# A change to a kernel

A Trainium2 kernel in Tile. Each change is traced through the code before it is run; then its result is given, and at the end why.

## The inputs

From the reference program:

~~~python
D_MODEL = 1024
BATCH = 1
SEQ = 256
DEPTH = 1
D_MIX = D_MODEL
D_MLSTM = D_MIX // 2
D_S5 = D_MIX - D_MLSTM
MLSTM_HEADS = 4
MLSTM_HEAD_DIM = D_MLSTM // MLSTM_HEADS
MLSTM_CHUNK = 64
CONV_WIDTH = 4
S5_GROUP_CH = 16
S5_GROUPS = D_S5 // S5_GROUP_CH
S5_STATE = 64
D_IN_PROJ = 4 * D_MLSTM + 2 * MLSTM_HEADS + D_S5
N_EXPERT_GROUPS = 4
EXPERTS_PER_GROUP = 8
N_EXPERTS = N_EXPERT_GROUPS * EXPERTS_PER_GROUP
TOP_K_IN_GROUP = 2
D_EXPERT = 512
EPS = 1e-6
LAMBDA_RE_MAX = -1e-4
kernel_name = "hymba_mlstm_s5_hiermoe_block"
~~~

The reference program's inputs, by name, type and shape:

~~~text
x: float32 [1, 256, 1024]
norm_mix_g: float32 [1, 1024]
w_in: float32 [1, 1024, 2568]
conv_w: float32 [1, 4, 1024]
conv_b: float32 [1, 1024]
i_bias: float32 [1, 4]
f_bias: float32 [1, 4]
mlstm_norm_g: float32 [1, 512]
s5_lambda_re: float32 [1, 32, 64]
s5_lambda_im: float32 [1, 32, 64]
s5_log_dt: float32 [1, 32]
s5_b_re: float32 [1, 32, 64, 16]
s5_b_im: float32 [1, 32, 64, 16]
s5_c_re: float32 [1, 32, 16, 64]
s5_c_im: float32 [1, 32, 16, 64]
s5_d: float32 [1, 32, 16]
s5_glu_w: float32 [1, 32, 16, 32]
s5_glu_b: float32 [1, 32, 32]
w_out: float32 [1, 1024, 1024]
norm_ffn_g: float32 [1, 1024]
router_group_w: float32 [1, 1024, 4]
router_group_b: float32 [1, 4]
router_expert_w: float32 [1, 1024, 32]
router_expert_b: float32 [1, 32]
expert_w_gate: float32 [1, 32, 1024, 512]
expert_w_up: float32 [1, 32, 1024, 512]
expert_w_down: float32 [1, 32, 512, 1024]
norm_final_g: float32 [1024]
~~~

## The kernel

This version passes the check below. Parts that the changes do not touch are left out, as marked.

~~~python
import math
from contextlib import ExitStack
import concourse.bass as bass
import concourse.tile as tile
from concourse import mybir
from concourse.masks import make_identity
from concourse._compat import with_exitstack
F32 = mybir.dt.float32
F32R = mybir.dt.float32r
BF16 = mybir.dt.bfloat16
U32 = mybir.dt.uint32
I32 = mybir.dt.int32
AF = mybir.ActivationFunctionType
OP = mybir.AluOpType
AX = mybir.AxisListType
P = 128
D = 1024
EPS = 1e-6
PLACES = 64
NEG = -1.0e30
MAGIC = 1.5 * 2.0 ** 23
TWO_PI = 2.0 * math.pi
PI_A = 6.28125
PI_B = 0.0019350051879882812
PI_C = TWO_PI - PI_A - PI_B
SAFE_2PI = 6.2831845
MOST = 2.0 ** 31 - 128
SAFE_PI = 3.1415925
def cuts(t, *sizes, start=0):
    out, at = [], start
    for s in sizes:
        s = s if isinstance(s, tuple) else (s,)
        n = math.prod(s)
        v = t[:, at:at + n]
        if len(s) > 1:
            names = "abcd"[: len(s)]
            v = v.rearrange(f"p ({' '.join(names)}) -> p {' '.join(names)}", **dict(zip(names, s)))
        out.append(v)
        at += n
    assert at <= t.shape[1], (at, t.shape)
    return out
def fr(ap, *dims):
    return bass.AP(tensor=ap.tensor, offset=ap.offset, ap=[list(ap.ap[0])] + [list(d) for d in dims])
def mixed(large, small, every=1, count=1):
    small = iter(small)
    for i, _ in enumerate(large):
        if (i + 1) % every == 0:
            for _ in range(count):
                next(small, None)
    run(small)
def run(steps):
    for _ in steps:
        pass
@with_exitstack
def tile_hymba(ctx, tc, x, norm_mix_g, w_in, conv_w, conv_b, i_bias, f_bias, mlstm_norm_g,
# ... lines 56 to 58 left out
    V, A, G, T, SP = nc.vector, nc.scalar, nc.gpsimd, nc.tensor, nc.sync
    TT, TS, STT, ACT = V.tensor_tensor, V.tensor_scalar, V.scalar_tensor_tensor, A.activation
    MM, TR = T.matmul, T.transpose
    ctx.enter_context(tc.manual_schedule())
    ctx.enter_context(nc.allow_non_contiguous_dma(reason="small parameters"))
    pool = ctx.enter_context(tc.tile_pool(name="sb", bufs=1))
    pp = ctx.enter_context(tc.tile_pool(name="ps", bufs=1, space=bass.MemoryType.PSUM))
    serial = [0]
    def half(i, dt=F32):
        serial[0] += 1
        return pool.tile([P, 2048], dt, tag=f"half{i}", name=f"half{i}_{serial[0]}")
    xall = pool.tile([P, 3072], F32, name="xs")
    xs = cuts(xall, (2, 1024))[0]
    xp = cuts(xall.bitcast(BF16), (3, 2, 1024))[0]
    Y = pool.tile([P, 2, 512], F32R, name="Y")
    Sc = pool.tile([P, 2, 128], F32R, name="Sc")
    mw = pool.tile([P, 3840], F32, name="mw")
    ident = pool.tile([P, P], F32, name="ident")
    cst = pool.tile([P, 1584], F32, name="cst")
    PS = pp.tile([P, 8, 512], F32, name="psum")
    (g1, g2, gbias, mask8, mask2, dl16, dlt4, half_pi, neg_half, one, idx, ssq, en, rd, sq, sc, mgh, hb) = cuts(
        cst, 8, 8, 1, 8, 2, 16, 4, 1, 8, 1, 128, 2, (2, 4), (2, 4), (2, 4), (2, 4), 4, 4)
    (lg, gm, tv, msk, m12, rk, wt, el, es, pen, gw, w1, w2, r2, s2, cnt) = cuts(
        cst, (2, 40), (2, 8), (2, 8), (2, 32), (2, 2, 32), (2, 32), (2, 32), (2, 32), (2, 4), (2, 4), 2, 2, 2, 2, 2, 2,
        start=228)
    tri, ones, cap, rbias, rw, rTB, ldt0, sh, wp = cuts(
        cst, 128, 128, 128, 40, (8, 40), 80, 2, (2, 2), 2, start=752)
    oh = cuts(cst.bitcast(BF16), (2, 4, 64), start=2 * 1176)[0]
    rpt = cuts(cst.bitcast(BF16), (2, 3), start=2 * 1496)[0]
    rtmp, rp = cuts(cst, 2, 2, start=1500)
    ru = pool.tile([P, 2, 2, 8], U32, name="ru")
    cnti = pool.tile([P, 8], I32, name="cnti")
    RO = (14, 16, 18, 11, 10, 4, 19, 15, 7, 17, 20, 21, 12, 8, 22, 1, 6, 0, 2, 3, 9, 13, 5)
    NP = len(RO)
# ... lines 93 to 96 left out
    def fetch(upto):
        for n in range(len(place), min(upto, 192)):
# ... lines 99 to 105 left out
            elif pr < 15:
                w = cuts(w, (2, 1024))[0]
                parts = [(w, w_down[0, 2 * pr + e].rearrange("(p c) n -> p c n", c=4)[:, 2 * q:2 * q + 2])]
            else:
                src = w_down[0, es].rearrange("e (p c) n -> p e c n", c=4)
                if h < 3:
                    w = cuts(w, (2, 4, 256))[0]
                    parts = [(w[:, e], src[:, e, :, 256 * h:256 * h + 256]) for e in range(2)]
                else:
                    w = cuts(w, (2, 2, 4, 128))[0]
                    parts = [(w[:, k, e], src[:, e, :, 768 + 128 * k:896 + 128 * k])
# ... lines 117 to 134 left out
    def load_w(g, tags, parts=1):
        for j in range(2):
            w = cuts(half(tags[j]), (4, 512))[0]
            for i in range(parts):
                n = 4 // parts
                SP.dma_start(w[:, n * i:n * i + n, :],
                             wv[:, 4 * j + n * i:4 * j + n * i + n, wcol[g]:wcol[g] + 512])
            for i in range(2):
                raw[g, 2 * j + i] = w[:, 2 * i:2 * i + 2].rearrange("p c n -> p (c n)")
    def load_wo(k, tag):
        w = cuts(half(tag), (2, 1024))[0]
        SP.dma_start(w, wo[:, k:k + 2, :])
        for i in range(2):
            raw["w", k + i] = w[:, i]
    make_identity(nc, ident)
    A.dma_start(xs[:, 1, :], xv[1])
    A.dma_start(rowsA[0:16, 0:2], log_dt[0].rearrange("(r g) -> r g", g=2))
    A.dma_start(rowsA[16:32, :], lam_re[0].rearrange("(r g) n -> r (g n)", g=2))
    SP.dma_start(xs[:, 0, :], xv[0])
    SP.dma_start(rowsA[32:48, :], lam_im[0].rearrange("(r g) n -> r (g n)", g=2))
    A.dma_start(g1, norm_mix_g[0].rearrange("(p c) -> p c", c=8))
# ... lines 156 to 159 left out
    G.affine_select(mask8, mask8, pattern=[[-16, 8]], base=0, channel_multiplier=1, compare_op=OP.is_ge, fill=0.0)
    G.affine_select(mask8, mask8, pattern=[[16, 8]], base=15, channel_multiplier=-1, compare_op=OP.is_ge, fill=0.0)
# ... lines 162 to 172 left out
    SP.dma_start(gbias[32:36, :], i_bias[0].rearrange("(h o) -> h o", o=1))
    SP.dma_start(rowsB[0:32, :], conv_w[0].rearrange("w (t c) -> w t c", c=P))
    gb = glu_b[0].rearrange("(t g) (k c) -> k t g c", g=8, k=2)
    for k in range(2):
        SP.dma_start(rowsB[32 + 4 * k:36 + 4 * k, :].rearrange("t (g c) -> t g c", g=8), gb[k])
    SP.dma_start(rowsB[40:48, :], conv_b[0].rearrange("(t c) -> t c", c=P))
    SP.dma_start(rowsB[48:52, :], mlstm_norm_g[0].rearrange("(t c) -> t c", c=P))
    SP.dma_start(rowsB[52:68, 0:32], s5_d[0].rearrange("(r g) h -> r (g h)", g=2))
    SP.dma_start(rowsB[68:76, :], norm_ffn_g[0].rearrange("(t c) -> t c", c=P))
    load_w("v", (9, 6))
    V.memset(half_pi, math.pi / 2)
    V.memset(neg_half, -0.5)
    V.memset(one, 1.0)
    Bp = [cuts(half(10 + i), (16, 4, 2, 16))[0] for i in range(2)]
    for i in range(2):
        G.memset(Bp[i], 0.0)
    TT(dl16[0:32, :], ident[0:32, 0:16], ident[0:32, 16:32], OP.add)
    V.tensor_copy(dlt4[0:32, :], ident[0:32, 0:4])
    V.tensor_copy(dlt4[32:64, :], ident[32:64, 32:36])
    TT(mask2, mask8[:, 0:2], mask8[:, 2:4], OP.add)
    TT(mask2, mask2, mask8[:, 4:6], OP.add)
    TT(mask2, mask2, mask8[:, 6:8], OP.add)
    def rpow(dst, src, scale, n):
        G.tensor_scalar(dst, src, scale, EPS, OP.mult, OP.add)
        G.tensor_tensor(dst, dst, neg_half[:, 0:n], OP.pow)
    for _ in range(8):
        MM(PS[:, 0, 0:128], ident, ident, start=True, stop=True)
    XB = (2, 3, 6, 7)
    xT = [PS[:, XB[c // 2], 256 * (c % 2):256 * (c % 2) + 256] for c in range(8)]
    scr = cuts(half(13), (2, 1024))[0]
    rB, dg = cuts(mw, 256, (2, 128), start=1032)
    h32 = cuts(half(20), (8, 2, 128))[0]
    flat = lambda t, c: t[:, c].rearrange("p b t -> p (b t)")
    STT(scr[:, 0, :], xs[:, 0, :], 1.0 / D, xs[:, 0, :], OP.mult, OP.mult, accum_out=ssq[:, 0:1])
    V.tensor_copy(ldt0[0:16], rowsA[0:16, 0:2])
    V.tensor_copy(rowsA[0:16, :].rearrange("p (g n) -> p g n", g=2), fr(ldt0[0:16], (1, 2), (0, 64)))
    for b in range(2):
        for c in range(8):
            TR(xT[c][:, 128 * b:128 * b + 128], xs[:, b, c::8], ident)
    TR(PS[:, 4, 0:48], rowsA[0:48, :], ident[0:48, 0:48])
    for _ in range(2):
        MM(PS[:, 0, 0:128], ident, ident, start=True, stop=True)
    STT(scr[:, 0, 0:512], xs[:, 1, 0:512], 1.0 / D, xs[:, 1, 0:512], OP.mult, OP.mult, accum_out=sh[:, 1, 0:1])
    ACT(scr[:, 1, 0:512], xs[:, 1, 512:], AF.Square, scale=1.0 / 32, accum_out=sh[:, 1, 1:2])
    rpow(ssq[:, 0:1], ssq[:, 0:1], 1.0, 1)
    G.tensor_scalar(ssq[:, 1:2], sh[:, 1, 0:1], sh[:, 1, 1:2], EPS, OP.add, OP.add)
    G.tensor_tensor(ssq[:, 1:2], ssq[:, 1:2], neg_half[:, 0:1], OP.pow)
    p = dict(zip(["dt", "lr", "lrdt", "mag", "th", "n", "r", "ab", "sin", "cos", "f", "hi", "lo", "den", "am1",
                  "cr", "ci", "t1", "t2", "rho4"], [spar[:, i] for i in range(20)]))
    V.tensor_copy(rT, PS[:, 4, 0:48])
    ldt, lre, lim = rT[:, 0:16], rT[:, 16:32], rT[:, 32:48]
    ACT(p["dt"], ldt, AF.Exp)
    TS(p["lr"], lre, -1e-4, None, OP.min)
    for b in range(2):
        TS(dg[:, b], ident, ssq[:, b:b + 1], None, OP.mult)
        MM(PS[:, 5, 128 * b:128 * b + 128], ones, dg[:, b], start=True, stop=True, skip_group_check=True)
    for _ in range(3):
        MM(PS[:, 0, 0:128], ident, ident, start=True, stop=True)
    TT(p["lrdt"], p["lr"], p["dt"], OP.mult)
    TT(p["th"], lim, p["dt"], OP.mult)
    V.tensor_copy(rB, PS[:, 5, 0:256])
    for c in range(8):
        STT(flat(h32, c), xT[c], g1[:, c:c + 1], rB, OP.mult, OP.mult)
    G.iota(idx, pattern=[[1, 128]], base=0, channel_multiplier=0, allow_small_or_imprecise_dtypes=True)
    G.memset(La[0:36], 0.0)
    G.memset(La[0:4], 1.0)
    G.memset(R[0:36], 0.0)
    G.memset(cap, 0.0)
    G.affine_select(cap, cap, pattern=[[1, 128]], base=0, channel_multiplier=-1, compare_op=OP.is_ge, fill=NEG)
    G.memset(rw, 0.0)
    G.memset(rbias, NEG)
    Tz = cuts(half(16), (16, 4, 2, 16))[0]
    G.memset(Tz, 0.0)
    SP.dma_start(rw[:, :, 0:4], rg_w[0].rearrange("(k p) n -> p k n", p=P))
    SP.dma_start(rw[:, :, 8:40], re_w[0].rearrange("(k p) n -> p k n", p=P))
    SP.dma_start(rbias[:, 0:4], bass.AP(tensor=rg_b.tensor, offset=rg_b.offset, ap=[[0, P], [1, 4]]))
    SP.dma_start(rbias[:, 8:40], bass.AP(tensor=re_b.tensor, offset=re_b.offset, ap=[[0, P], [1, 32]]))
    SP.dma_start(g2, norm_ffn_g[0].rearrange("(p c) -> p c", c=8))
    SP.dma_start(gw0, glu_w[0].rearrange("(t g) h c -> (g h) t c", g=8))
    load_w("k", (8, 22))
    hH, hL = [cuts(half(4 + i, F32R), (8, 2, 128))[0] for i in range(2)]
    def rnd(e, dst, src, scale=1.0, magic=MAGIC):
        e.tensor_scalar(dst, src, scale, magic, OP.mult, OP.add)
        e.tensor_scalar(dst, dst, 1.0, -magic, OP.mult, OP.add)
    def cmul(dr, di, xr, xi, yr, yi, t1, t2):
        TT(t1, xr, yr, OP.mult)
        TT(t2, xi, yi, OP.mult)
        TT(dr, t1, t2, OP.subtract)
        TT(t1, xr, yi, OP.mult)
        TT(t2, xi, yr, OP.mult)
        TT(di, t1, t2, OP.add)
    ACT(p["mag"], p["lrdt"], AF.Exp)
    ACT(p["rho4"], p["lrdt"], AF.Exp, scale=4.0)
    U4, rho = cuts(half(18), (16, 64), (16, 64))
    b64 = lambda ap: fr(ap, (1, 16), (0, 64))
    ACT(rho, b64(p["rho4"]), AF.Copy)
    ACT(R[32:36], fr(dlt4[32:36], (0, 2), (1, 4), (0, 128)), AF.Copy)
    rnd(V, p["n"], p["th"], 1.0 / TWO_PI)
    STT(p["r"], p["n"], -PI_A, p["th"], OP.mult, OP.add)
    STT(p["r"], p["n"], -PI_B, p["r"], OP.mult, OP.add)
    STT(p["r"], p["n"], -PI_C, p["r"], OP.mult, OP.add)
    TS(p["r"], p["r"], SAFE_PI, -SAFE_PI, OP.min, OP.max)
    STT(p["ab"], p["r"], -1.0, p["r"], OP.mult, OP.max)
    ACT(p["sin"], p["r"], AF.Sin)
    ACT(p["cos"], p["ab"], AF.Sin, scale=-1.0, bias=half_pi)
    for q in range(2):
        A.copy(hH[:, 4 * q:4 * q + 4], h32[:, 4 * q:4 * q + 4])
    TT(p["t1"], p["lr"], p["lr"], OP.mult)
    TT(p["t2"], lim, lim, OP.mult)
# ... lines 282 to 286 left out
    TT(Apw[:, 1, 1, :], p["mag"], p["sin"], OP.mult)
    TS(p["am1"], Apw[:, 0, 1, :], -1.0, None, OP.add)
    TT(p["t1"], p["am1"], p["lr"], OP.mult)
    TT(p["t2"], Apw[:, 1, 1, :], lim, OP.mult)
# ... lines 291 to 302 left out
    def powers(e, dst, X, first, flip, i, t0, t1):
# ... lines 304 to 308 left out
        xI = fr(X[:, 1], (0, n), (16, 16), (1, 16))
        at = slice(4 - n, 4)
        e.tensor_tensor(t0[:, at], aR, xI if i else xR, OP.mult)
        e.tensor_tensor(t1[:, at], aI, xR if i else xI, OP.mult)
        e.tensor_tensor(t0[:, at], t0[:, at], t1[:, at], OP.add if i else OP.subtract)
        yield
        for g in range(2):
            pr = slice(64 * g, 64 * g + 64)
            if n < 4:
                ACT(dst[pr, :, 0, g, :], X[pr, i], AF.Copy)
            ACT(dst[pr, :, at, g, :].rearrange("p r k h -> p k r h"), t0[pr, at], AF.Copy,
                scale=-1.0 if i and flip else 1.0)
        yield
    t00, t01 = cuts(half(21), (4, 16, 16), (4, 16, 16))
    t10, t11 = cuts(half(7), (4, 16, 16), (4, 16, 16))
    pb = [powers(V, Bp[0], Bb, 0, False, 0, t00, t01), powers(V, Bp[1], Bb, 0, False, 1, t10, t11)]
    for g in pb:
        run(g)
    TS(p["f"], p["r"], 4.0 / TWO_PI, None, OP.mult)
    rnd(V, p["n"], p["f"])
    TT(p["f"], p["f"], p["n"], OP.subtract)
# ... lines 330 to 334 left out
    def angles():
        G.memset(ta[:, :, 0:1], 0)
        for k in range(6):
            n = 2 ** k
            G.tensor_tensor(ta[:, :, n:2 * n], ta[:, :, 0:n], fr(fold[k % 2], (1, 16), (0, n)), OP.add)
            if k < 5:
                G.tensor_tensor(fold[(k + 1) % 2], fold[k % 2], fold[k % 2], OP.add)
    pieces = [(g, i) for g in "o" for i in range(4)] + [("w", k) for k in (4, 5, 6, 7, 0, 1, 2, 3)]
    ROUNDED = (2, 9, 8, 1, 0, 3)
    RESTS = (3, 19, 22, 6, 2, 9)
    ready = {}
    made, rests = [], []
    def prep(upto, es=(G, G)):
        for n in range(len(ready), upto):
            i = n % 2
            if i == 0:
                made[:] = cuts(half(ROUNDED[n // 2], F32R), 1024, 1024)
                rests[:] = cuts(half(RESTS[n // 2], F32R), 1024, 1024)
            w = raw[pieces[n]]
            A.copy(made[i], w)
            es[i].tensor_tensor(rests[i], w, made[i].bitcast(F32), OP.subtract)
            ready[pieces[n]] = made[i], rests[i]
    def proj32T(g, bk):
        for c in range(8):
            w = raw[g, c // 2]
            for m in range(4):
                at = 512 * (c % 2) + 128 * m
                MM(PS[:, bk + m // 2, 256 * (m % 2):256 * (m % 2) + 256], w[:, at:at + 128], flat(h32, c),
                   start=c == 0 and m % 2 == 0, stop=c == 7, skip_group_check=True)
            yield
    def proj32N(g, bks):
        for c in range(8):
            for b in range(2):
                MM(PS[:, bks[b], :], h32[:, c, b], raw[g, c // 2][:, 512 * (c % 2):512 * (c % 2) + 512],
                   start=c == 0, stop=c == 7, skip_group_check=True)
            yield
    def projN(g, bks, i):
        wh, wl = ready[g, i]
        for cc in range(2):
            c = 2 * i + cc
            ns = slice(512 * cc, 512 * cc + 512)
            for b in range(2):
                o = PS[:, bks[b], :]
                MM(o, hH[:, c, b], wh[:, ns], start=c == 0, stop=False, skip_group_check=True)
                yield
                MM(o, hH[:, c, b], wl[:, ns], start=False, stop=False, skip_group_check=True)
                yield
                MM(o, hL[:, c, b], wh[:, ns], start=False, stop=c == 7, skip_group_check=True)
                yield
    qs = proj32T("q", 2)
    run(proj32T("u", 0))
    for c in range(8):
        MM(PS[0:36, 4, 0:256], wg[:, c], flat(h32, c), start=c == 0, stop=c == 7)
    for i, cn in enumerate((cnr, cni)):
        for t in range(4):
            TR(PS[:, 6 + i, 128 * t:128 * t + 128], cn[:, t, :], ident)
    for a, copy in enumerate((V.tensor_copy, A.copy)):
        for k in range(4):
            for q in range(4):
                copy(U4[32 * k:32 * k + 32, 8 * a + q:8 * a + 8:4, :],
                     PS[32 * q:32 * q + 32, a, :].rearrange("p (m c k) -> p m c k", m=2, k=4)[:, :, :, 3 - k])
    angles()
# ... lines 397 to 399 left out
    for i in range(2):
        for g in range(2):
            pr = slice(64 * g, 64 * g + 64)
            A.copy(CT[pr, i].rearrange("p (t q) h -> p t q h", t=4),
                   PS[pr, 6 + i, :].rearrange("p (t q g h) -> p g t q h", t=4, q=4, g=2)[:, g])
    ACT(Gt[0:36], PS[0:36, 4, 0:256], AF.Identity, bias=gbias[0:36, 0:1])
# ... lines 406 to 409 left out
    def transposeB(i):
        dst = (BTr, BTi)[i]
        for t in range(4):
            bk = (6, 7, 4, 5)[t]
            for r in range(4):
                TR(PS[:, bk, 128 * r:128 * r + 128], Bp[i][:, 4 * t + r].rearrange("p k g h -> p (k g h)"), ident)
                yield
            src = PS[:, bk, :].rearrange("p (r s) -> p r s", r=4)
            (A.copy if t == 3 else V.tensor_copy)(dst[:, 4 * t:4 * t + 4, :], src)
    def kernelK():
        for t in range(4):
            for q in range(4):
                r = 4 * t + q
                for i, cf in enumerate((smA[:, 688 + 512:], smA[:, 176:])):
                    MM(PS[32 * q:32 * q + 32, 0, 128 * t:128 * t + 128], cf[:, 16 * r:16 * r + 32],
                       Bp[i][:, r].rearrange("p k g h -> p (k g h)"), start=i == 0, stop=i == 1,
                       skip_group_check=True, tile_position=(0, 32 * q))
                    yield
    K4 = PS[:, 1, :].rearrange("p (t q h) -> p (t q) h", t=4, q=4)[:, :, 0:16]
    def transposeK():
        for t in range(4):
            TR(PS[:, 1, 128 * t:128 * t + 128], K4T[:, 128 * t:128 * t + 128], ident)
            yield
    Vr = PS[:, 6:8, :].rearrange("p a (r c) -> p (a r) c", c=64)
    Vi = PS[:, 4:6, :].rearrange("p a (r c) -> p (a r) c", c=64)
    def inputs_to_states():
        for r in range(16):
            MM(Vr[:, r, :], BTr[:, r, :], U4[:, r, :], start=True, stop=True, skip_group_check=True)
            yield
            MM(Vi[:, r, :], BTi[:, r, :], U4[:, r, :], start=True, stop=True, skip_group_check=True)
            yield
    def conv(gi, bk):
        ms = [(m, 4 * gi + m, PS[:, bk + m // 2, 256 * (m % 2):256 * (m % 2) + 256]) for m in range(4)]
        for m, i, src in ms:
            ACT(pre[:, m], src, AF.Identity, scale=cw[:, 3, i:i + 1], bias=cb[:, i:i + 1])
        yield
        for m, i, src in ms:
            for s in range(1, 4):
                STT(pre[:, m, s:], src[:, 0:256 - s], cw[:, 3 - s, i:i + 1], pre[:, m, s:], OP.mult, OP.add)
            yield
        for m, i, src in ms:
            ACT(qk[:, i], pre[:, m], AF.Silu)
        yield
    TS(nci, CT[:, 1], -1.0, None, OP.mult)
    STT(Bc[0:4], Gt[0:4], -1.0, Gt[0:4], OP.mult, OP.max)
    for _ in range(4):
        next(qs)
    ACT(sinT, ta, AF.Sin, scale=SAFE_2PI * 2.0 ** -32)
    ACT(tb, ta, AF.Abs, scale=2.0 ** -32)
    ACT(cosT, tb, AF.Sin, scale=-SAFE_2PI, bias=half_pi)
    V.memset(rho[:, :, 0:1], 0.0)
    load_w("o", (19, 21))
    for i in range(2):
        run(transposeB(i))
    run(inputs_to_states())
    ACT(Bc[0:4], Bc[0:4], AF.Exp, scale=-1.0)
    ACT(Bc[0:4], Bc[0:4], AF.Ln, bias=one[0:4, 0:1])
    STT(Mx[0:4], Gt[0:4], 0.0, Bc[0:4], OP.min, OP.subtract)
    V.tensor_tensor_scan(Bc[0:4], fr(one[0:4], (0, 256)), Mx[0:4], 0.0, OP.mult, OP.add)
    V.tensor_copy(mr[32:36], Bc[0:4])
    TT(La[32:36], Gt[32:36], mr[32:36], OP.subtract)
    V.tensor_tensor_scan(Mx[32:36], fr(one[32:36], (0, 256)), La[32:36], 0.0, OP.mult, OP.max)
    TT(mr[32:36], mr[32:36], Mx[32:36], OP.add)
    TS(Mx[0:4], Mx[32:36], -1.0, None, OP.mult)
    TT(R[0:4], fr(Mx[0:4], (128, 2), (0, 4), (1, 128)), fr(dlt4[0:4], (0, 2), (1, 4), (0, 128)), OP.mult)
    run(kernelK())
    A.copy(K4T, PS[:, 0, :])
    TR(PS[:, 1, 0:76], rowsB[0:76, :], ident[0:76, 0:76])
    A.copy(rTB[:, 0:76], PS[:, 1, 0:76])
    next(qs)
    run(transposeK())
    run(qs)
    tt = cuts(half(12), (3, 8, 64))[0]
    zr, zi = cuts(half(13), (16, 64), (16, 64))
    fl = lambda ap: ap.rearrange("p r c -> p (r c)")
    def rotate(n):
        rs = slice(8 * n, 8 * n + 8)
        cT, sT, z, w = [t[:, rs] for t in (cosT, sinT, zr, zi)]
        a, b, c = [tt[:, i] for i in range(3)]
        TT(a, Vr[:, rs], cT, OP.mult)
        TT(b, Vi[:, rs], sT, OP.mult)
        TT(c, Vi[:, rs], cT, OP.mult)
        TT(w, Vr[:, rs], sT, OP.mult)
        TT(z, a, b, OP.add)
        TT(w, c, w, OP.subtract)
        for t in (z, w):
            V.tensor_tensor_scan(fl(t), fl(rho[:, rs]), fl(t), 0.0, OP.mult, OP.add)
        TT(a, z, cT, OP.mult)
        TT(b, w, sT, OP.mult)
        TT(c, z, sT, OP.mult)
        TT(z[:, :, 1:64], a[:, :, 0:63], b[:, :, 0:63], OP.subtract)
        TT(a, w, cT, OP.mult)
        TT(w[:, :, 1:64], a[:, :, 0:63], c[:, :, 0:63], OP.add)
        for t in (z, w):
            V.memset(t[:, :, 0:1], 0.0)
    rotate(0)
    TT(dd[0:32], fr(dsk[0:32], (1, 16), (0, 16)), fr(dl16[0:32], (0, 16), (1, 16)), OP.mult)
    TT(KX, fr(K4, (32, 16), (0, 2), (1, 16)), fr(mask2, (0, 16), (1, 2), (0, 16)), OP.mult)
    TT(dd2[0:32], fr(dd[0:32], (16, 16), (0, 2), (1, 16)), fr(mask2[0:32], (0, 16), (1, 2), (0, 16)), OP.mult)
    TT(KX[0:32], KX[0:32], dd2[0:32], OP.add)
    cv = conv(0, 2)
    qk = cuts(half(7), (8, 256))[0]
    next(cv)
    for j, a, b, n in ((0, 0, 96, 32), (1, 0, 64, 64), (2, 0, 32, 32), (2, 32, 64, 32), (2, 64, 96, 32), (3, 0, 0, 128)):
        A.copy(Tz[b:b + n, :, j], KX[a:a + n])
    for _ in range(4):
        next(cv)
    prep(2)
    rotate(1)
    next(cv)
    run(proj32N("v", (0, 1)))
    load_wo(4, 6)
    for b in range(2):
        A.copy(va[:, b, :, 0:128], PS[:, b, :].rearrange("p (h t) -> p h t", h=4))
    Cp = Bp
    t00, t01 = cuts(half(0), (4, 16, 16), (4, 16, 16))
    t10, t11 = cuts(half(1), (4, 16, 16), (4, 16, 16))
    pc = [powers(V, Cp[0], CT, 1, True, 0, t00, t01), powers(V, Cp[1], CT, 1, True, 1, t10, t11)]
    for g in pc:
        run(g)
    fetch(1)
    load_wo(6, 0)
    load_wo(2, 17)
    prep(4)
    V.memset(va[:, :, :, 128:129], 1.0)
    TT(rw, rw, fr(g2n, (1, 8), (0, 40)), OP.mult)
    G.memset(tri, 1.0)
    G.affine_select(tri, tri, pattern=[[1, 128]], base=-1, channel_multiplier=-1, compare_op=OP.is_ge, fill=0.0)
    gbd = cuts(smB, (4, 2, 8, 16))[0]
    TS(hb, gbv[:, 1], 0.5, None, OP.mult)
    TS(mgh, mg, 0.5, None, OP.mult)
    SJ = ((0, 0), (1, 1), (0, 1))
    DB = (6, 4, 5)
    Em = cuts(half(21), (3, 4, 128))[0]
    def states_to_outputs(n):
        w, x = ((Tz, U4), (Cp[0], zr), (Cp[1], zi))[n]
        for h in range(2):
            for q in range(4):
                for s in range(2):
                    r = 8 * h + 4 * s + q
                    MM(PS[64 * s:64 * s + 64, h, 128 * q:128 * q + 128], x[:, r, :],
                       w[:, r].rearrange("p j g h -> p (j g h)"), start=n == q == 0, stop=n == 2, skip_group_check=True)
    def outputs_back():
        for h in range(2):
            for j in range(4):
                for q in range(4):
                    MM(PS[32 * q:32 * q + 32, (6, 4)[h], 128 * j:128 * j + 128], YT[:, h, q, 32 * j:32 * j + 32], ident,
                       start=j == 0, stop=True, skip_group_check=True)
            for s in range(2):
                ACT(yg[:, 2 * h + s].rearrange("p (c j) -> p c j", j=4),
                    fr(PS[:, (6, 4)[h], 64 * s:], (1, 64), (128, 4)), AF.Gelu_apprx_tanh)
    def scores():
        for h in range(4):
            for i, (s, j) in enumerate(SJ):
                MM(PS[:, (6, 4, 2)[i], 128 * h:128 * h + 128], qk[:, 4 + h, 128 * s:128 * s + 128],
                   qk[:, h, 128 * j:128 * j + 128], start=True, stop=True, skip_group_check=True)
                yield
    def logweights(i):
        s, j = SJ[i]
        MM(PS[:, DB[i], :], La[0:36, 128 * s:128 * s + 128], R[0:36, j].rearrange("p h t -> p (h t)"),
           start=True, stop=True)
    run(proj32T("k", 2))
    load_wo(0, 20)
    states_to_outputs(0)
    fetch(3)
    for i in range(2):
        logweights(i)
        TT(Em[:, i], PS[:, DB[i], :].rearrange("p (h t) -> p h t", h=4), fr(cap, (0, 4), (1, 128)), OP.min)
    prep(6)
    states_to_outputs(1)
    logweights(2)
    for b in range(2):
        TR(PS[:, 7, 4 * b:4 * b + 4], mr[32:36, 128 * b:128 * b + 128], ident[32:36, 32:36])
    ACT(Em[:, 2], PS[:, DB[2], :].rearrange("p (h t) -> p h t", h=4), AF.Exp)
    ACT(en, PS[:, 7, 0:8].rearrange("p (b h) -> p b h", b=2), AF.Exp, scale=-1.0)
    for i in range(2):
        ACT(Em[:, i], Em[:, i], AF.Exp)
    for k in range(2):
        G.tensor_tensor(gbd[:, :, k], fr(gw0[:, :, 16 * k:16 * k + 16], (32, 4), (0, 8), (1, 16)),
                        fr(mask8, (0, 4), (1, 8), (0, 16)), OP.mult)
    states_to_outputs(2)
    fetch(5)
    prep(8)
    h12 = half(12)
    yg, zs = cuts(h12, (4, 256), (4, 256))
    YT = cuts(h12, (2, 4, 128), start=1024)[0]
    tO = fr(yg, (512, 2), (1, 512))
    zt = cuts(mw, (2, 256), start=3088)[0]
    for h in range(2):
        (V.tensor_copy if h else A.copy)(YT[:, h], PS[:, h, :].rearrange("p (q f) -> p q f", q=4))
    outputs_back()
    cv = conv(1, 2)
    mHb, mLb = cuts(half(13, F32R), (4, 256), (4, 256))
    def glu(t):
        bk = t % 2
        for k in range(2):
            MM(PS[:, bk, 256 * k:256 * k + 256], gbd[:, t, k].rearrange("p g c -> p (g c)"), yg[:, t, :],
               start=True, stop=True, skip_group_check=True)
        ACT(zt[:, t % 2], PS[:, bk, 256:512], AF.Tanh, scale=0.5, bias=hb[:, t:t + 1])
        TS(zs[:, t], PS[:, bk, 0:256], gbv[:, 0, t:t + 1], 0.5, OP.add, OP.mult)
        yield
        STT(zs[:, t], zt[:, t % 2], 1.0, zs[:, t], OP.add, OP.mult)
        A.copy(mHb[:, t], zs[:, t])
        TT(mLb[:, t], zs[:, t], mHb[:, t].bitcast(F32), OP.subtract)
    def gated(ts):
        gl = [glu(t) for t in ts]
        for g in gl:
            next(g)
        return gl
    next(cv)
    for i in range(4):
        run(projN("o", (5, 7), i))
        if i == 0:
            for g in gated((0, 1)):
                run(g)
            for m in range(4):
                next(cv)
        if i == 1:
            next(cv)
        if i == 2:
            gl = gated((2, 3))
    for b in range(2):
        ACT(tO[:, b], PS[:, (5, 7)[b], :], AF.Tanh, scale=0.5)
    for g in gl:
        run(g)
    SP.dma_start(cap[0:8], norm_final_g.rearrange("(c n) -> c n", c=8))
    fetch(8)
    run(scores())
    fetch(9)
    for i in range(3):
        STT(Em[:, i], PS[:, (6, 4, 2)[i], :].rearrange("p (h t) -> p h t", h=4), 128.0 ** -0.5, Em[:, i], OP.mult, OP.mult)
    prep(10, (G, V))
    prep(12, (G, V))
    fetch(11)
    AVB = ((3, 6), (4, 2))
    n4 = lambda j, h: PS[:, AVB[j][h // 2], 129 * (h % 2):129 * (h % 2) + 129]
    def weighted(j):
        for h in range(4):
            srcs = ((0, 0),) if j == 0 else ((0, 2), (1, 1))
            for n, (s, i) in enumerate(srcs):
                MM(n4(j, h), Em[:, i, h, :], va[:, s, h, :], start=n == 0, stop=n == len(srcs) - 1,
                   skip_group_check=True)
    hq = cuts(mw, (2, 4, 128), start=1032)[0]
    def normalise(j):
        for i in range(2):
            (A.copy if j else V.tensor_copy)(hh[:, j, 2 * i:2 * i + 2],
                                             PS[:, AVB[j][i], 0:258].rearrange("p (h t) -> p h t", h=2))
        if j:
            for h in range(4):
                ACT(hq[:, j, h], hh[:, j, h, 0:128], AF.Square, accum_out=sq[:, j, h:h + 1])
            yield
        den, v = hh[:, j, :, 128], hh[:, j, :, 0:128]
        STT(rd[:, j], den, -1.0, den, OP.mult, OP.max)
        TT(rd[:, j], rd[:, j], en[:, j], OP.max)
        V.reciprocal(rd[:, j], rd[:, j])
        if not j:
            for h in range(4):
                STT(hq[:, j, h], v[:, h], 1.0, v[:, h], OP.mult, OP.mult, accum_out=sq[:, j, h:h + 1])
        TT(sc[:, j], rd[:, j], rd[:, j], OP.mult)
        TT(sq[:, j], sq[:, j], sc[:, j], OP.mult)
        rpow(sq[:, j], sq[:, j], 1.0 / 128, 4)
        yield
        STT(v, tO[:, j].rearrange("p (h t) -> p h t", h=4), 1.0, v, OP.add, OP.mult)
        yield
        TT(sc[:, j], sq[:, j], rd[:, j], OP.mult)
        TT(v, v, fr(sc[:, j], (1, 4), (0, 128)), OP.mult)
    WB = (0, 1, 5, 7)
    def outs(n, k, bs=(0, 1), halves=(0, 1)):
        wh, wl = ready["w", k]
        mh, ml = (mHa, mLa) if k < 4 else (mHb, mLb)
        for b in bs:
            ts = slice(128 * b, 128 * b + 128)
            for m, w in ((mh, wh), (mh, wl), (ml, wh)):
                for i in halves:
                    MM(PS[:, WB[2 * b + i], :], m[:, k % 4, ts], w[:, 512 * i:512 * i + 512],
                       start=False, stop=n == 7 and m is ml, skip_group_check=True)
            yield
    for b in range(2):
        for i in range(2):
            MM(PS[:, WB[2 * b + i], :], ident, xs[:, b, 512 * i:512 * i + 512], start=True, stop=False,
               skip_group_check=True)
    nm = [normalise(j) for j in range(2)]
    for n in range(2):
# ... lines 693 to 697 left out
    for j in (0, 1, 0, 0, 1, 1):
        next(nm[j], None)
    fetch(15)
    run(outs(2, 6))
    def merge(j):
        bk = (3, 6)[j]
        for h in range(4):
            TR(PS[:, bk, 128 * h:128 * h + 128], hh[:, j, h, 0:128], ident)
        mf = cuts(mw, (4, 128), start=1032 + 512 * j)[0]
        TT(mf, PS[:, bk, :].rearrange("p (h t) -> p h t", h=4), fr(mgh, (1, 4), (0, 128)), OP.mult)
        yield
        A.copy(mHa[:, :, 128 * j:128 * j + 128], mf)
        TT(mLa[:, :, 128 * j:128 * j + 128], mf, mHa[:, :, 128 * j:128 * j + 128].bitcast(F32), OP.subtract)
    mg_ = [merge(b) for b in range(2)]
# ... lines 712 to 727 left out
    LB = (2, 4)
    def residual(b, q):
        V.tensor_copy(x1[:, b, 512 * q:512 * q + 512], PS[:, WB[2 * b + q], :])
    def squares(b, q, e):
        cs = slice(512 * q, 512 * q + 512)
        if e is V:
            STT(junk1, x1[:, b, cs], 1.0 / D, x1[:, b, cs], OP.mult, OP.mult, accum_out=sh[:, b, q:q + 1])
        else:
            ACT(junk1, PS[:, WB[2 * b + q], :], AF.Square, scale=1.0 / 32, accum_out=sh[:, b, q:q + 1])
        if q:
            G.tensor_scalar(r2[:, b:b + 1], sh[:, b, 0:1], sh[:, b, 1:2], EPS, OP.add, OP.add)
            G.tensor_tensor(r2[:, b:b + 1], r2[:, b:b + 1], neg_half[:, 0:1], OP.pow)
    def transpose1(b, q):
        bk = ((2, 3), (4, 6))[b][q]
        for c in range(4):
            TR(PS[:, bk, 128 * c:128 * c + 128], x1[:, b, 512 * q + 128 * c:512 * q + 128 * c + 128], ident)
        A.copy(x1T[:, b, 4 * q:4 * q + 4], PS[:, bk, :].rearrange("p (c t) -> p c t", c=4))
    def logits(b, q):
        for c in range(4 * q, 4 * q + 4):
            MM(PS[:, LB[b], 0:40], x1T[:, b, c], rw[:, c, :], start=c == 0, stop=c == 7, skip_group_check=True)
    def choose(b):
        STT(lg[:, b], PS[:, LB[b], 0:40], r2[:, b:b + 1], rbias, OP.mult, OP.add)
        yield
        V.max(gm[:, b], lg[:, b, 0:8])
# ... lines 752 to 755 left out
        yield
        STT(el[:, b].rearrange("p (g e) -> p g e", g=4), fr(pen[:, b], (1, 4), (0, 8)), NEG,
            lg[:, b, 8:40].rearrange("p (g e) -> p g e", g=4), OP.mult, OP.add)
        yield
# ... lines 760 to 766 left out
    def warm(n, bk):
        for _ in range(n):
            MM(PS[:, bk, 0:128], ident, ident, start=True, stop=True)
    def rank(b):
        rp = PS[:, LB[b], 64:96]
        MM(rp, tri, msk[:, b], start=b == 0, stop=True, skip_group_check=True)
        yield
        STT(rk[:, b], rp, 1.0, msk[:, b], OP.add, OP.mult)
        yield
        onehots(0, (0, 1), (b,))
        yield
    def weights(b):
        TS(es[:, b], lg[:, b, 0:4], gm[:, b, 0:1], None, OP.subtract)
        TS(w2[:, b:b + 1], tv[:, b, 1:2], tv[:, b, 0:1], None, OP.subtract)
        ACT(es[:, b], es[:, b], AF.Exp, accum_out=gw[:, b:b + 1])
        ACT(w2[:, b:b + 1], w2[:, b:b + 1], AF.Exp)
        STT(w1[:, b:b + 1], w2[:, b:b + 1], 1.0, gw[:, b:b + 1], OP.add, OP.mult)
        V.reciprocal(w1[:, b:b + 1], w1[:, b:b + 1])
        TT(w2[:, b:b + 1], w2[:, b:b + 1], w1[:, b:b + 1], OP.mult)
        TS(wt[:, b], m12[:, b, 1], w2[:, b:b + 1], None, OP.mult)
        STT(wt[:, b], m12[:, b, 0], w1[:, b:b + 1], wt[:, b], OP.mult, OP.add)
    def parts_of_x(b, q):
        cs, t = slice(512 * q, 512 * q + 512), sqs[:, 512 * q:512 * q + 512]
        r, src = xp[:, :, b, cs], PS[:, WB[2 * b + q], :]
        A.copy(r[:, 0], src)
        yield
        TT(t, src, r[:, 0], OP.subtract)
        yield
        A.copy(r[:, 1], t)
        yield
        TT(r[:, 2], t, r[:, 1], OP.subtract)
        yield
    def parts_of_factors():
        V.tensor_copy(rpt[:, :, 0], r2)
        TT(rtmp, r2, rpt[:, :, 0], OP.subtract)
        V.tensor_copy(rpt[:, :, 1], rtmp)
        TT(rpt[:, :, 2], rtmp, rpt[:, :, 1], OP.subtract)
    xg, act, aT, ow = cuts(mw, (8, 256), 512, (4, 128), (2, 2, 64))
    places = idx[:, 1:65]
    GB, UB, DN = 2, 4, (3, 6)
    def gather_first(b, steps):
        for k, q in steps:
            for c in range(4):
                MM(PS[:, DN[q], 128 * c:128 * c + 128], xp[:, k, b, 4 * q + c::8],
                   oh[:, b, 0:2].rearrange("p e s -> p (e s)"), start=c == b == k == 0, stop=b == 1 and k == 2,
                   skip_group_check=True)
            if b and k == 2:
                gains(DN[q], slice(4 * q, 4 * q + 4), slice(0, 128))
    def factors(js, bk):
        for j in js:
            at = PS[:, bk, 4 * j:4 * j + 3]
            for b in range(2):
                MM(at, oh[:, b, 2 * j:2 * j + 2].rearrange("p e s -> p (e s)"), rpt[:, b], start=b == 0, stop=b == 1,
                   skip_group_check=True)
            V.tensor_reduce(rp[:, j:j + 1], at, AX.X, OP.add)
    def gains(bk, cs, ss):
        n, m = cs.stop - cs.start, ss.stop - ss.start
        TT(xg[:, cs, ss], PS[:, bk, :].rearrange("p (c s) -> p c s", c=n), fr(g2[:, cs], (1, n), (0, m)), OP.mult)
    def onehots(e0, es, bs=(0, 1)):
        for b in bs:
            for e in es:
                TS(oh[:, b, e], places, rk[:, b, e0 + e:e0 + e + 1], None, OP.is_equal)
    def gather(es):
        n = 8 // len(es)
        ss = slice(64 * es[0], 64 * es[-1] + 64)
        m = ss.stop - ss.start
        for f in range(8 // n):
            for c in range(n):
                for b in range(2):
                    for k in range(3):
                        MM(PS[:, DN[f % 2], m * c:m * c + m], xp[:, k, b, n * f + c::8],
                           oh[:, b].rearrange("p e s -> p (e s)")[:, ss], start=c == b == k == 0, stop=b == 1 and k == 2,
                           skip_group_check=True)
            gains(DN[f % 2], slice(n * f, n * f + n), ss)
    def scatter_weights(pr):
        for b in range(2):
            for e in range(2):
                TS(ow[:, b, e], places, rk[:, b, 2 * pr + e:2 * pr + e + 1], wt[:, b, 2 * pr + e:2 * pr + e + 1],
                   OP.is_equal, OP.mult)
    def scatter_operand(pr):
        bk = DN[1] if pr == 15 else UB
        for b in range(2):
            TR(PS[:, bk, 128 * b:128 * b + 128], ow[:, b].rearrange("p e s -> p (e s)"), ident)
        src = PS[:, bk, 0:256].rearrange("p (b t) -> p b t", b=2)
        V.tensor_reduce(weight(pr), PS[:, bk, 0:256], AX.X, OP.add)
        TS(Sc if pr < 14 else S1[:, pr - 14], src, 0.0, None, OP.not_equal)
    def weight(pr):
        n = int(pr == 15)
        return wp[:, n:n + 1]
    def wide(bk, lhs, c, n, w):
        for e in range(2):
            MM(PS[64 * e:64 * e + 64, bk, 0:w[e].shape[-1]], lhs[:, c, 64 * e:64 * e + 64], w[e], start=c == 0,
               stop=c == n - 1, skip_group_check=True)
    def weigh(pr, src, hi, lo):
        w = weight(pr)
        ACT(hi, src, AF.Copy, scale=w)
        STT(lo, src, w, hi.bitcast(F32), OP.mult, OP.subtract)
    def weigh_half(pr, n):
        weigh(pr, PS[:, DN[n], :], Y[:, 0], Y[:, 1])
    def scatter(n):
        for b in range(2):
            for k in range(2):
                MM(PS[:, WB[2 * b + n], :], Sc[:, b], Y[:, k], start=False, stop=False, skip_group_check=True)
    def scatter1(pr, b, cs, to, start, stop):
        for y in (yh, yl):
            MM(to, S1[:, pr - 14, b], y[:, cs], start=start and y is yh, stop=stop and y is yl, skip_group_check=True)
    part = {(b, q): parts_of_x(b, q) for b in range(2) for q in range(2)}
    sqs, junk1 = cuts(mw, 1024, 512, start=2048)
# ... lines 875 to 922 left out
    gather_first(0, ((0, 0), (0, 1), (1, 0), (1, 1), (2, 0), (2, 1)))
    MM(PS[:, LB[1], 64:96], ones, msk[:, 0], start=True, stop=False, skip_group_check=True)
    run(ch)
    next(part[1, 0])
# ... lines 927 to 934 left out
    def down(pr, to):
        for c in range(4):
            for n in range(2):
                wide(DN[n], to, c, 4, [place[pr, 2, 2 * (c // 2) + e][:, c % 2, 512 * n:512 * n + 512] for e in range(2)])
            if c % 2:
                fetch(12 * pr + NP + 9 + c)
    tag = lambda n: RO[n % NP]
    for pr in range(16):
# ... lines 943 to 948 left out
        for c in range(8):
# ... lines 950 to 955 left out
            if c == 3 and pr == 0:
                factors((0,), DN[0])
                for b in range(2):
                    MM(PS[:, DN[1], 0:32], ones, msk[:, b], start=b == 0, stop=b == 1, skip_group_check=True)
                V.tensor_reduce(cnt[:, 0:1], PS[:, DN[1], 0:32], AX.X, OP.max)
                V.tensor_copy(cnti[:, 0:1], cnt[:, 0:1])
                onehots(0, (2, 3))
                scatter_weights(0)
        ACT(act, PS[:, GB, :], AF.Silu, scale=rp[:, pr % 2:pr % 2 + 1])
        for c in range(8):
            wide(UB, xin, c, 8, [place[pr, 1, 2 * (c // 4) + e][:, c % 4] for e in range(2)])
            if c % 4 == 3:
                fetch(base + NP + c // 2 + 5)
            if c == 3 and pr == 15:
                scatter_operand(15)
        STT(act, PS[:, UB, :], rp[:, pr % 2:pr % 2 + 1], act, OP.mult, OP.mult)
        if 0 < pr < 15:
            scatter(1)
        if pr == 14:
# ... lines 975 to 977 left out
            for c in range(8):
                MM(PS[:, DN[c // 4], 128 * (c % 4):128 * (c % 4) + 128], fr(ident[0:8, c:c + 1], (0, 128)), cap[0:8],
                   start=True, stop=True, skip_group_check=True)
            for n in range(2):
                (A.copy if n else V.tensor_copy)(ng[:, 512 * n:512 * n + 512], PS[:, DN[n], :])
        for c in range(4):
            TR(PS[:, GB, 128 * c:128 * c + 128], act[:, c::4], ident)
        for h, copy in enumerate((A.copy, V.tensor_copy)):
# ... lines 986 to 1009 left out
    def last_down(k):
        _, n, bk, _ = parts[k]
        for c in range(4):
            wide(bk, a15, c, 4, [place[15, 2, k][:, e, c] if k < 3 else place[15, 2, 3][:, k - 3, e, c] for e in range(2)])
        yield
        if k < 3:
            weigh(15, PS[:, bk, 0:n], yh[:, cols[k]], yl[:, cols[k]])
        else:
            ACT(Yl[:, k - 3], PS[:, bk, 0:n], AF.Copy, scale=weight(15))
    def last_scatter(k):
        _, n, _, bk = parts[k]
        for b in range(2):
            to = PS[:, bk, n * b:n * b + n]
            if k < 3:
                scatter1(15, b, cols[k], to, b == 0, True)
            else:
                MM(to, S1[:, 1, b].bitcast(F32), Yl[:, k - 3], start=b == 0, stop=True, skip_group_check=True)
    def last_sum(k):
        _, n, _, bk = parts[k]
        TT(x2[:, :, cols[k]], x2[:, :, cols[k]], PS[:, bk, 0:2 * n].rearrange("p (b n) -> p b n", b=2), OP.add)
# ... lines 1030 to 1135 left out
_INS = ["x", "norm_mix_g", "w_in", "conv_w", "conv_b", "i_bias", "f_bias", "mlstm_norm_g", "s5_lambda_re",
# ... lines 1137 to 1139 left out
_OUTS = [((1, 256, 1024), "float32")]
def kernel(**inputs):
# ... lines 1142 to 1148 left out
    for name in _INS:
        a = _np.ascontiguousarray(inputs[name])
        arrays[f"in_{name}_dram"] = a
        args.append(nc.dram_tensor(f"in_{name}_dram", a.shape, _mybir.dt.from_np(a.dtype), kind="ExternalInput").ap())
    for i, (shape, dtype) in enumerate(_OUTS):
        dt = _mybir.dt.from_np(_np.dtype(dtype))
        args.append(nc.dram_tensor(f"out_{i}_dram", shape, dt, kind="ExternalOutput").ap())
# ... lines 1156 to 1160 left out
~~~

## The check

Each version is built for the chip and then run in the instruction-level simulator with its race detector on. The run must end, and the outputs must be finite and agree with the reference within bounds. A version can fail by a data race, a semaphore race, a deadlock, NaN or inf, wrong values, a read of memory that it has not written, or a refusal by the build. The simulator fills memory that was never written with NaN and refuses most reads of bytes that still belong to an earlier tile. Tile gives a tile its slot at its first write; tiles of one tag take their slots in the order in which the code first writes them, while other ready work may be reordered; a deadlock over slots is found when the kernel is built.

## Change 1, to the kernel above

~~~diff
--- before.py
+++ after.py
@@ -203,7 +203,11 @@
     rB, dg = cuts(mw, 256, (2, 128), start=1032)
     h32 = cuts(half(20), (8, 2, 128))[0]
     flat = lambda t, c: t[:, c].rearrange("p b t -> p (b t)")
-    STT(scr[:, 0, :], xs[:, 0, :], 1.0 / D, xs[:, 0, :], OP.mult, OP.mult, accum_out=ssq[:, 0:1])
+    for b in range(2):
+        STT(scr[:, b, 0:512], xs[:, b, 0:512], 1.0 / D, xs[:, b, 0:512], OP.mult, OP.mult, accum_out=sh[:, b, 0:1])
+        ACT(scr[:, b, 512:], xs[:, b, 512:], AF.Square, scale=1.0 / 32, accum_out=sh[:, b, 1:2])
+        G.tensor_scalar(ssq[:, b:b + 1], sh[:, b, 0:1], sh[:, b, 1:2], EPS, OP.add, OP.add)
+        G.tensor_tensor(ssq[:, b:b + 1], ssq[:, b:b + 1], neg_half[:, 0:1], OP.pow)
     V.tensor_copy(ldt0[0:16], rowsA[0:16, 0:2])
     V.tensor_copy(rowsA[0:16, :].rearrange("p (g n) -> p g n", g=2), fr(ldt0[0:16], (1, 2), (0, 64)))
     for b in range(2):
@@ -212,11 +216,6 @@
     TR(PS[:, 4, 0:48], rowsA[0:48, :], ident[0:48, 0:48])
     for _ in range(2):
         MM(PS[:, 0, 0:128], ident, ident, start=True, stop=True)
-    STT(scr[:, 0, 0:512], xs[:, 1, 0:512], 1.0 / D, xs[:, 1, 0:512], OP.mult, OP.mult, accum_out=sh[:, 1, 0:1])
-    ACT(scr[:, 1, 0:512], xs[:, 1, 512:], AF.Square, scale=1.0 / 32, accum_out=sh[:, 1, 1:2])
-    rpow(ssq[:, 0:1], ssq[:, 0:1], 1.0, 1)
-    G.tensor_scalar(ssq[:, 1:2], sh[:, 1, 0:1], sh[:, 1, 1:2], EPS, OP.add, OP.add)
-    G.tensor_tensor(ssq[:, 1:2], ssq[:, 1:2], neg_half[:, 0:1], OP.pow)
     p = dict(zip(["dt", "lr", "lrdt", "mag", "th", "n", "r", "ab", "sin", "cos", "f", "hi", "lo", "den", "am1",
                   "cr", "ci", "t1", "t2", "rho4"], [spar[:, i] for i in range(20)]))
     V.tensor_copy(rT, PS[:, 4, 0:48])
@@ -459,8 +458,9 @@
     ACT(cosT, tb, AF.Sin, scale=-SAFE_2PI, bias=half_pi)
     V.memset(rho[:, :, 0:1], 0.0)
     load_w("o", (19, 21))
-    for i in range(2):
-        run(transposeB(i))
+    run(transposeB(0))
+    next(qs)
+    run(transposeB(1))
     run(inputs_to_states())
     ACT(Bc[0:4], Bc[0:4], AF.Exp, scale=-1.0)
     ACT(Bc[0:4], Bc[0:4], AF.Ln, bias=one[0:4, 0:1])
@@ -494,6 +494,7 @@
         TT(w, c, w, OP.subtract)
         for t in (z, w):
             V.tensor_tensor_scan(fl(t), fl(rho[:, rs]), fl(t), 0.0, OP.mult, OP.add)
+        yield
         TT(a, z, cT, OP.mult)
         TT(b, w, sT, OP.mult)
         TT(c, z, sT, OP.mult)
@@ -502,11 +503,14 @@
         TT(w[:, :, 1:64], a[:, :, 0:63], c[:, :, 0:63], OP.add)
         for t in (z, w):
             V.memset(t[:, :, 0:1], 0.0)
-    rotate(0)
+        yield
+    rot = [rotate(n) for n in range(2)]
+    next(rot[0])
     TT(dd[0:32], fr(dsk[0:32], (1, 16), (0, 16)), fr(dl16[0:32], (0, 16), (1, 16)), OP.mult)
     TT(KX, fr(K4, (32, 16), (0, 2), (1, 16)), fr(mask2, (0, 16), (1, 2), (0, 16)), OP.mult)
     TT(dd2[0:32], fr(dd[0:32], (16, 16), (0, 2), (1, 16)), fr(mask2[0:32], (0, 16), (1, 2), (0, 16)), OP.mult)
     TT(KX[0:32], KX[0:32], dd2[0:32], OP.add)
+    run(rot[0])
     cv = conv(0, 2)
     qk = cuts(half(7), (8, 256))[0]
     next(cv)
@@ -515,7 +519,7 @@
     for _ in range(4):
         next(cv)
     prep(2)
-    rotate(1)
+    run(rot[1])
     next(cv)
     run(proj32N("v", (0, 1)))
     load_wo(4, 6)
@@ -596,7 +600,8 @@
     tO = fr(yg, (512, 2), (1, 512))
     zt = cuts(mw, (2, 256), start=3088)[0]
     for h in range(2):
-        (V.tensor_copy if h else A.copy)(YT[:, h], PS[:, h, :].rearrange("p (q f) -> p q f", q=4))
+        V.tensor_copy(YT[:, h], PS[:, h, :].rearrange("p (q f) -> p q f", q=4))
+    run(projN("o", (5, 7), 0))
     outputs_back()
     cv = conv(1, 2)
     mHb, mLb = cuts(half(13, F32R), (4, 256), (4, 256))
@@ -617,16 +622,15 @@
             next(g)
         return gl
     next(cv)
-    for i in range(4):
+    for i in range(1, 4):
         run(projN("o", (5, 7), i))
-        if i == 0:
+        if i == 1:
             for g in gated((0, 1)):
                 run(g)
             for m in range(4):
                 next(cv)
-        if i == 1:
+        if i == 2:
             next(cv)
-        if i == 2:
             gl = gated((2, 3))
     for b in range(2):
         ACT(tO[:, b], PS[:, (5, 7)[b], :], AF.Tanh, scale=0.5)
@@ -813,12 +817,12 @@
             if b and k == 2:
                 gains(DN[q], slice(4 * q, 4 * q + 4), slice(0, 128))
     def factors(js, bk):
-        for j in js:
-            at = PS[:, bk, 4 * j:4 * j + 3]
+        at = PS[:, bk, 0:8].rearrange("p (j k) -> p j k", j=2)
+        for n, j in enumerate(js):
             for b in range(2):
-                MM(at, oh[:, b, 2 * j:2 * j + 2].rearrange("p e s -> p (e s)"), rpt[:, b], start=b == 0, stop=b == 1,
-                   skip_group_check=True)
-            V.tensor_reduce(rp[:, j:j + 1], at, AX.X, OP.add)
+                MM(at[:, j, 0:3], oh[:, b, 2 * j:2 * j + 2].rearrange("p e s -> p (e s)"), rpt[:, b],
+                   start=n == b == 0, stop=b == 1, skip_group_check=True)
+        V.tensor_reduce(rp[:, js[0]:js[-1] + 1], at[:, js[0]:js[-1] + 1, 0:3], AX.X, OP.add)
     def gains(bk, cs, ss):
         n, m = cs.stop - cs.start, ss.stop - ss.start
         TT(xg[:, cs, ss], PS[:, bk, :].rearrange("p (c s) -> p c s", c=n), fr(g2[:, cs], (1, n), (0, m)), OP.mult)
~~~

### Trace

**Step 1, the hunks in order.**
- H1: the norm sums of both blocks of 128 tokens (b = 0 and 1) become a loop. V and A each take half of `xs[:, b]`, writing `scr[:, b]`, `sh[:, b, 0:2]` and, through G, `ssq[:, b]`.
- H2: the old sums for b = 1 and `rpow(ssq[:, 0:1], ...)` go.
- H3: one `next(qs)` (PSUM banks 2, 3) goes between `transposeB(0)` and `transposeB(1)`.
- H4: `rotate` becomes a generator with two yields. Its tail runs after the `KX`/`dd` lines. The second call becomes `run(rot[1])`.
- H5: both `YT` copies go to V, and `projN("o", (5, 7), 0)` moves ahead of `outputs_back()`.
- H6: the loop starts at 1; `gated((0, 1))` and four `next(cv)` sit at i = 1, the last `next(cv)` at i = 2.
- H7: `factors` uses one `start` per call and one reduce over all its j.

**Step 2, H1: bytes and first writers.** Are the new reads written? `sh` is cut from `cst` at 752 + 384 + 40 + 320 + 80 + 2 = 1578, four columns, ending at 1582 before `wp`. For b = 0, STT writes `sh[:, 0, 0:1]` and ACT writes `sh[:, 0, 1:2]`; G reads both afterwards. For b = 1 the columns are 1580 and 1581. `rTB` ends at 1576 and `ldt0` at 1578, so nothing overlaps. `neg_half` is filled by `V.memset(neg_half, -0.5)` before. `scr` is `cuts(half(13), (2, 1024))`: V writes columns 0:512 and A 512:1024 of row b, which are disjoint.

Value: V gives the sum of x²/1024 over the first half; A gives (x/32)² = x²/1024 over the second. G adds the two and EPS, then raises to -0.5. For b = 0 the old path was the full sum times 1.0 plus EPS, the same quantity. Each operation form already appears in the removed batch-1 lines, and G touches only SBUF.

**Step 3, H1/H2: order and removed waits.** V now meets `xs[:, 1]` before the `ldt0` copy, and A meets `xs[:, 0]`, loaded on SP. Can either load be waiting for them? Both loads are issued earlier, and `rowsA` loads do not depend on the sums, so there is no cycle. `ssq` is first consumed by `TS(dg[:, b], ident, ssq[:, b:b + 1], ...)`, later in program order; Tile draws that edge from the access. `sh` returns in `squares`, long after. `rpow` itself remains for `normalise`.

**Step 4, H3: the projection.** `proj32T` has eight yields. Before: 4, 1, then `run(qs)` for three. Now: 4 (c = 0..3), 1 (c = 4) between the transposes, 1 (c = 5), and `run(qs)` for c = 6, 7. Every c is still issued in order, so `start=c == 0 and m % 2 == 0` fires in the same place and `stop` at c = 7. Does anything disturb banks 2 and 3 between? `transposeB` uses `(6, 7, 4, 5)[t]`, `inputs_to_states` uses 4 to 7, `kernelK` bank 0, `transposeK` bank 1. None does. c = 4 reads `raw["q", 2]`; one `load_w` call sets all four entries, so it exists once the first `next(qs)` finds `raw["q", 0]`. A later use of the same tile was already in the old text, so its tag has not been handed on by this point.

**Step 5, H4: the split rotation.** `next(rot[0])` runs the products and scans, then stops. All reads of `Vr` and `Vi` that `rot[0]` makes (rows 0:8, banks 6 and 4) come before that yield. The middle lines read `K4` (bank 1), `dsk`, `dl16`, `mask2` and write `dd`, `KX`, `dd2`. Do they overwrite something the tail still needs? The tail needs `zr`, `zi`, `tt`, and rows 0:8 of `cosT`, `sinT`. `tt` and the z pair are fresh tiles of tags half12 and half13, and their printed cuts do not name `KX` or `dd`. The lines that place `KX`, `dd`, `cosT` and `sinT` are left out, so an overlap with the low half of `cosT` cannot be excluded here; nothing printed points to one.

`rot[0]` is then exhausted, tail and boundary memsets included, before `rot[1]` starts. Hence `tt`, shared by both, has no interleaving. `run(rot[1])` executes both pieces, because `run` iterates to the end; a bare call, which would have done nothing, occurs nowhere. n is a function argument, so each generator keeps its own slice: 0:8 and 8:16.

**Step 6, H5: projN ahead of outputs_back.** Is the operand ready? `pieces` begins with ("o", 0..3), and `prep(8)` above makes all four. Is bank 5 or 7 still holding data? Bank 5 got `logweights(2)`, read by `ACT(Em[:, 2], PS[:, DB[2], :]...)`; bank 7 got the `mr` transposes, read by `ACT(en, ...)`. Both reads precede in program order, so the matmuls wait on them through Tile's dependencies.

Then c = 0 starts each bank and leaves it open until i = 3. Intervening banks: `outputs_back` 6 and 4, `conv(1, 2)` 2 and 3, `glu` 0 and 1. No other `start` falls in 5 or 7, so no written bits are lost.

**Step 7, H5: YT.** V reads banks 0 and 1, written by `states_to_outputs`; both f32, PSUM to SBUF, legal on V. `YT` occupies columns 1024 to 2047 of half12, the same as `zs`. `zs` is first written in `gated`, after `outputs_back` has read `YT`, and the dependency is tracked in one tile.

**Step 8, H6: the trips.** projN runs 0, then 1, 2, 3: all four, `stop` at c = 7. `conv` yields 1 + 4 + 1 = 6 times; calls are 1 before the loop, 4 at i = 1, 1 at i = 2, total 6. The sixth issues the `Silu` writes of `qk[:, 4..7]`, before `scores`. `gl` is bound at i = 2 and finished after `tO`. `tO` overlays `yg`, but `glu(2)` and `glu(3)` issue their matmul reads of `yg` at `next(g)`, before the `ACT(tO...)` writes. `zt` slots 0 and 1 are free again, as the pair (0, 1) was run to the end at i = 1.

**Step 9, H7: factors.** With js = (0,): n = b = 0 starts, b = 1 accumulates, and the reduce takes `at[:, 0:1, 0:3]` into `rp[:, 0:1]`. With js = (0, 1): only j = 0, b = 0 has `start`; it clears the whole 2 KiB bank over all four quadrants, since the output spans 128 partitions. Does j = 1, b = 0 add to stale data at columns 4:7? The Trainium skill's PSUM page says a matmul without the first flag overwrites where the bit is clear, and columns 4:7 are disjoint from 0:3. So it overwrites, and b = 1 adds. With js = (1,), n = 0 still starts.

The reduce reads [128, 2, 3], skipping unwritten columns 3 and 7, and yields [128, 2] into `rp`, which is two columns wide. One PSUM input on V is legal. Other callers lie in left-out lines; contiguous ascending js fits.

**Step 10, weighing.** No printed line gives a fault. The riskiest new access is the unstarted j = 1 matmul in `factors`, closed by `start=n == b == 0` together with the bank-wide clear. The open point is where `KX` lies relative to `cosT`. The forecast is a pass.

Verdict before the run: it passes the check (chance of passing: 90 in 100).

### Result

The version passed the check. It also gave the right result on a Trainium2 chip.

## Why change 1 passed

A near version was refused by the build:

~~~text
AssertionError: tensor_scalar on nc.gpsimd: op0=pow and op1=bypass must each be one of bypass, add, subtract, mult, max, min, is_equal, is_gt, is_ge, is_le, is_lt, the Pool engine's TENSOR_SCALAR op set (neuron-cc: NCC_IXCG966 "Instruction engine check failed (Pool)"; a bit-vector op pair is a Vector-engine-only form there, NCC_IBIR766). not_equal and the bit-vector ops run on nc.vector.tensor_scalar; divide, pow, mod and abs_max on neither engine's tensor_scalar
  line 1157, in kernel: tile_hymba(tc, *args)
  line 219, in tile_hymba: G.tensor_scalar(ssq[:, 1:2], ssq[:, 1:2], -0.5, None, OP.pow)
~~~

From that version to this one (the hunks that bear on the fault; 7 others are left out):

~~~diff
--- before.py
+++ after.py
@@ -204,5 +204,9 @@
     h32 = cuts(half(20), (8, 2, 128))[0]
     flat = lambda t, c: t[:, c].rearrange("p b t -> p (b t)")
-    STT(scr[:, 0, :], xs[:, 0, :], 1.0 / D, xs[:, 0, :], OP.mult, OP.mult, accum_out=ssq[:, 0:1])
+    for b in range(2):
+        STT(scr[:, b, 0:512], xs[:, b, 0:512], 1.0 / D, xs[:, b, 0:512], OP.mult, OP.mult, accum_out=sh[:, b, 0:1])
+        ACT(scr[:, b, 512:], xs[:, b, 512:], AF.Square, scale=1.0 / 32, accum_out=sh[:, b, 1:2])
+        G.tensor_scalar(ssq[:, b:b + 1], sh[:, b, 0:1], sh[:, b, 1:2], EPS, OP.add, OP.add)
+        G.tensor_tensor(ssq[:, b:b + 1], ssq[:, b:b + 1], neg_half[:, 0:1], OP.pow)
     V.tensor_copy(ldt0[0:16], rowsA[0:16, 0:2])
     V.tensor_copy(rowsA[0:16, :].rearrange("p (g n) -> p g n", g=2), fr(ldt0[0:16], (1, 2), (0, 64)))
@@ -213,9 +217,4 @@
     for _ in range(2):
         MM(PS[:, 0, 0:128], ident, ident, start=True, stop=True)
-    STT(scr[:, 0, 0:512], xs[:, 1, 0:512], 1.0 / D, xs[:, 1, 0:512], OP.mult, OP.mult, accum_out=sh[:, 1, 0:1])
-    ACT(scr[:, 1, 0:512], xs[:, 1, 512:], AF.Square, scale=1.0 / 32, accum_out=sh[:, 1, 1:2])
-    rpow(ssq[:, 0:1], ssq[:, 0:1], 1.0, 1)
-    V.tensor_scalar(ssq[:, 1:2], sh[:, 1, 0:1], sh[:, 1, 1:2], EPS, OP.add, OP.add)
-    G.tensor_scalar(ssq[:, 1:2], ssq[:, 1:2], -0.5, None, OP.pow)
     p = dict(zip(["dt", "lr", "lrdt", "mag", "th", "n", "r", "ab", "sin", "cos", "f", "hi", "lo", "den", "am1",
                   "cr", "ci", "t1", "t2", "rho4"], [spar[:, i] for i in range(20)]))
~~~

The easiest place to break was the exponent -0.5 on the Pool engine. The near version did it with `G.tensor_scalar(ssq[:, 1:2], ssq[:, 1:2], -0.5, None, OP.pow)`, and the build refused that line by name. The message gives the rule: a Pool `tensor_scalar` may use only bypass, add, subtract, mult, max, min and the comparisons is_equal, is_gt, is_ge, is_le and is_lt; pow is on neither engine's `tensor_scalar`.

This version splits the work. `G.tensor_scalar(ssq[:, b:b + 1], sh[:, b, 0:1], sh[:, b, 1:2], EPS, OP.add, OP.add)` uses add twice, which is in the set. `G.tensor_tensor(ssq[:, b:b + 1], ssq[:, b:b + 1], neg_half[:, 0:1], OP.pow)` takes the exponent as a tensor, so it is another instruction form. That form also stands in `rpow` of the passing kernel, and this run shows that the build accepts it.

The exponent is written first by `V.memset(neg_half, -0.5)`. The numbers also hold: `1.0 / D` on V equals the square of `scale=1.0 / 32` on A, so two halves of 512 and one EPS give the mean square of all 1024 columns plus EPS for each b.

The trace in hindsight. Step 2 decided it: it rested the operation forms on "already appears in the removed batch-1 lines", which is sound because those lines stand in a version that passed. It did not say that pow depends on the instruction form; the near version shows that it does.

Step 6 is false where it says "`prep(8)` above makes all four". `prep(2)` makes ("o", 0) and ("o", 1), and `prep(4)` makes ("o", 2) and ("o", 3); `prep(8)` adds ("w", 6) and ("w", 7). The operands are still ready.

Step 5 left open whether `KX` overlaps `cosT`, and step 9 rested on unseen callers of `factors`. The pass shows neither did harm on the tested inputs.

To carry over. When a change moves a power onto the Pool engine, check the op against that exact instruction form's set: pow is refused in `tensor_scalar`, while `tensor_tensor` with a filled exponent column was accepted here.
